# A change to a kernel

A Trainium2 kernel in Tile. Each change is traced through the code before it is run; then its result is given, and at the end why.

## The inputs

From the reference program:

~~~python
D_MODEL = 1024
BATCH = 1
SEQ = 1024
DEPTH = 2
N_AB_LAYERS = (DEPTH + 1) // 2
N_C_LAYERS = DEPTH // 2
RG_WIDTH = D_MODEL
RG_BLOCKS = 8
RG_BLOCK_DIM = RG_WIDTH // RG_BLOCKS
RG_CONV = 4
RG_C = 8.0
HG_WIDTH = D_MODEL
HG_HEAD_DIM = 128
HG_HEADS = HG_WIDTH // HG_HEAD_DIM
HG_CHUNK = 64
AB_IN_WIDTH = 2 * RG_WIDTH + 4 * HG_WIDTH
AB_MIX_WIDTH = RG_WIDTH + HG_WIDTH
AB_SPLITS = [RG_WIDTH, 2 * RG_WIDTH, 2 * RG_WIDTH + HG_WIDTH,
             2 * RG_WIDTH + 2 * HG_WIDTH, 2 * RG_WIDTH + 3 * HG_WIDTH]
RW_WIDTH = 2 * D_MODEL
RW_HEAD_DIM = 64
RW_HEADS = RW_WIDTH // RW_HEAD_DIM
RW_LORA = 64
RMS_EPS = 1e-6
GN_EPS = 64e-5
kernel_name = "hybrid_rglru_hgrn2_rwkv7_trunk"
_first_inputs = setup_inputs
_narrow_inputs = setup_inputs
~~~

The reference program's inputs, by name, type and shape:

~~~text
x: float32 [1, 1024, 1024]
ab_norm_g: float32 [1, 1024]
ab_w_in: float32 [1, 1024, 6144]
rg_conv_w: float32 [1, 4, 1024]
rg_conv_b: float32 [1, 1024]
rg_w_a: float32 [1, 8, 128, 128]
rg_b_a: float32 [1, 1024]
rg_w_x: float32 [1, 8, 128, 128]
rg_b_x: float32 [1, 1024]
rg_lambda: float32 [1, 1024]
hg_lb_logits: float32 [2, 1024]
hg_norm_g: float32 [1, 128]
ab_w_out: float32 [1, 2048, 1024]
c_norm_g: float32 [1, 1024]
c_mu: float32 [1, 6, 1024]
c_w_r: float32 [1, 1024, 2048]
c_w_k: float32 [1, 1024, 2048]
c_w_v: float32 [1, 1024, 2048]
c_w_g: float32 [1, 1024, 2048]
c_w0: float32 [1, 2048]
c_w1: float32 [1, 1024, 64]
c_w2: float32 [1, 64, 2048]
c_a0: float32 [1, 2048]
c_a1: float32 [1, 1024, 64]
c_a2: float32 [1, 64, 2048]
c_k_k: float32 [1, 2048]
c_k_a: float32 [1, 2048]
c_r_k: float32 [1, 32, 64]
c_lnx_g: float32 [1, 2048]
c_lnx_b: float32 [1, 2048]
c_w_o: float32 [1, 2048, 1024]
final_g: float32 [1024]
~~~

## The kernel

This version passes the check below. Parts that the changes do not touch are left out, as marked.

~~~python
import math
from contextlib import ExitStack
import concourse.bass as bass
import concourse.tile as tile
from concourse import mybir
from concourse.masks import make_identity
from concourse._compat import with_exitstack
F32 = mybir.dt.float32
F32R = mybir.dt.float32r
U32 = mybir.dt.uint32
AF = mybir.ActivationFunctionType
ALU = mybir.AluOpType
AX = mybir.AxisListType
PSUM = bass.MemoryType.PSUM
DRAM = bass.MemoryType.DRAM
P = 128
T = 1024
D = 1024
TH = 512
NK = D // P
NCH = TH // 64
NPAIR = 16
KAPPA = math.exp(-0.5)
@with_exitstack
def trunk_kernel(ctx: ExitStack, tc: tile.TileContext, I, out, dbg=None):
    nc = tc.nc
    V, S, G, PE = nc.vector, nc.scalar, nc.gpsimd, nc.tensor
    mult, add, sub = ALU.mult, ALU.add, ALU.subtract
    cp = ctx.enter_context(tc.tile_pool(name="cp", bufs=1))
    big = ctx.enter_context(tc.tile_pool(name="big", bufs=16))
    wp = ctx.enter_context(tc.tile_pool(name="wp", bufs=3))
    pp = ctx.enter_context(tc.tile_pool(name="pp", bufs=1, space=PSUM))
    dp = ctx.enter_context(tc.tile_pool(name="dp", bufs=1, space=DRAM))
    def pg(name):
        return pp.tile([P, 512], F32, tag="g", bufs=2, name=name)
    def pm(name):
        return pp.tile([P, 512], F32, tag="m", bufs=2, name=name)
    def pe_(name):
        return pp.tile([P, 512], F32, tag="e", bufs=1, name=name)
    def pq_(name):
        return pp.tile([P, 512], F32, tag="q", bufs=1, name=name)
    def ph_(name):
        return pp.tile([P, 512], F32, tag="h", bufs=1, name=name)
    def py_(name):
        return pp.tile([P, 512], F32, tag="y", bufs=1, name=name)
    def after(later, earlier):
        tc.add_manual_dep(later.ins, earlier.ins.name,
                          mybir.DependencyInfo(mybir.DependencyClass.NoSync, mybir.DependencyReason.DATA),
                          reason="order of activation tables")
    setup = ExitStack()
    tp = setup.enter_context(tc.tile_pool(name="tp", bufs=1))
    ident = cp.tile([P, P], F32, name="ident")
    make_identity(nc, ident)
    onesr = cp.tile([P, P], F32R, name="onesr")
    bdr = cp.tile([P, P], F32R, name="bdr")
    triu = cp.tile([P, P], F32, name="triu")
    rwm = cp.tile([P, P], F32, name="rwm")
    cols = cp.tile([P, 4], F32, name="cols")
# ... lines 59 to 62 left out
    sm64 = cp.tile([P, TH], F32, name="sm64")
# ... lines 64 to 67 left out
    strict = tp.tile([P, P], F32, name="strict")
# ... lines 69 to 75 left out
    tmpc = tp.tile([P, P], F32, name="tmpc")
# ... lines 77 to 80 left out
    cent = cp.tile([P, P], F32, name="cent")
    V.scalar_tensor_tensor(cent, tmpc, -1.0 / 64, ident, op0=mult, op1=add)
    groups = [
        [("ab_norm_g", 8), ("rg_conv_w", 32), ("rg_conv_b", 8), ("rg_b_a", 8), ("rg_b_x", 8),
# ... lines 85 to 89 left out
    for gi, grp in enumerate(groups):
        n = sum(r for _, r in grp)
        rows = tp.tile([P, P], F32, name=f"rows{gi}")
        r0 = 0
        for name, r in grp:
# ... lines 95 to 103 left out
            r0 += r
        ps = pm(f"prm_ps{gi}")
        PE.transpose(ps[:, :n], rows[:n, :], ident[:n, :n])
        pt = cp.tile([P, P], F32, name=f"prm{gi}")
        V.tensor_copy(pt[:, :n], ps[:, :n])
        r0 = 0
        for name, r in grp:
            prm[name] = pt[:, r0:r0 + r]
            r0 += r
    setup.close()
    lam = prm["rg_lambda"]
    small = cp.tile([P, 12, 8], F32, name="small")
    e_, y_, y2, hh, sp8, spn8, q0, q1, lb, omlb, q2, q3 = (small[:, i, :] for i in range(12))
    S.activation(e_, lam, AF.Abs)
    S.activation(e_, e_, AF.Exp, scale=-1.0)
    V.tensor_scalar(y_, e_, 2.0, None, op0=add)
    V.reciprocal(y_, y_)
    V.tensor_tensor(y_, y_, e_, op=mult)
    V.tensor_tensor(y2, y_, y_, op=mult)
    V.tensor_scalar(hh, y2, 1.0 / 17, 1.0 / 15, op0=mult, op1=add)
    for c in (13, 11, 9, 7, 5, 3, 1):
        V.tensor_tensor(hh, hh, y2, op=mult)
        V.tensor_scalar(hh, hh, 1.0 / c, None, op0=add)
    V.tensor_tensor(hh, hh, y_, op=mult)
    V.tensor_scalar(q0, lam, -1.0, 0.0, op0=mult, op1=ALU.max)
    V.scalar_tensor_tensor(q0, hh, 2.0, q0, op0=mult, op1=add)
    V.tensor_scalar(sp8, q0, 8.0, None, op0=mult)
# ... lines 131 to 137 left out
    V.tensor_tensor(q3, q3, q2, op=add)
    V.reciprocal(q3, q3)
    V.tensor_tensor(lb, q2, q3, op=mult)
    V.tensor_scalar(omlb, lb, -1.0, 1.0, op0=mult, op1=add)
    eye = cp.tile([P, 8, 32], F32, name="eye")
# ... lines 143 to 146 left out
    kam1 = cp.tile([P, 16], F32, name="kam1")
    V.tensor_scalar(kam1, prm["c_k_a"], -1.0, 1.0, op0=mult, op1=add)
    y0d = dp.tile([16, P, T], F32, name="y0d")
    h1d = dp.tile([T, D], F32, name="h1d")
    u1d = dp.tile([2, P, NK, TH], F32, name="u1d")
    rd = dp.tile([2, NPAIR, P, TH], F32, name="rd")
    gd = dp.tile([2, NPAIR, P, TH], F32, name="gd")
    y1d = dp.tile([16, P, T], F32, name="y1d")
    lod = dp.tile([2, 2, P, TH], F32, name="lod")
    def load_w(src, k, c, name):
        k2 = k // 2
        v = src.rearrange("(k p) c -> p k c", p=P)
        hs, ls = [], []
        for q in range(2):
            ks = slice(q * k2, (q + 1) * k2)
            st = wp.tile([P, k2, c], F32, tag="wst", bufs=2, name=f"wst_{name}")
            nc.sync.dma_start(st, v[:, ks])
            h, l = wsplit(st, k2, c, name)
            hs += [h[:, i] for i in range(k2)]
            ls += [l[:, i] for i in range(k2)]
        return hs, ls
    def wsplit(st, k2, c, name):
        h = wp.tile([P, k2, c], F32R, tag="wH", bufs=3, name=f"wH_{name}")
        l = wp.tile([P, k2, c], F32R, tag="wL", bufs=3, name=f"wL_{name}")
        G.tensor_scalar(h, st, 1.0, None, op0=mult)
        V.tensor_tensor(l, st, h.bitcast(F32), op=sub)
        return h, l
    def xtiles(name):
        return ([big.tile([P, TH], F32R, tag="xH", name=f"{name}H{k}") for k in range(NK)],
                [big.tile([P, TH], F32R, tag="xL", name=f"{name}L{k}") for k in range(NK)])
    def gemm(ps, w, xh, xl):
        h, l = w
        for k in range(NK):
            PE.matmul(ps, h[k], xh[k], start=(k == 0), stop=False)
            PE.matmul(ps, h[k], xl[k], start=False, stop=False)
            PE.matmul(ps, l[k], xh[k], start=False, stop=(k == NK - 1))
    def rms_rstd(pool, ss, n, width, name):
        v = pool.tile([P, n], F32, tag="rs_v", bufs=2, name=f"rsv_{name}")
        r = pool.tile([P, n], F32, tag="rs_r", bufs=2, name=f"rsr_{name}")
        t = pool.tile([P, n], F32, tag="rs_t", bufs=2, name=f"rst_{name}")
        V.tensor_scalar(v, ss, 1.0 / width, 1e-6, op0=mult, op1=add)
        S.activation(r, v, AF.Sqrt)
        V.reciprocal(r, r)
        V.tensor_tensor(t, r, r, op=mult)
        V.tensor_tensor(t, t, v, op=mult)
        V.tensor_scalar(t, t, -0.5, 1.5, op0=mult, op1=add)
        V.tensor_tensor(r, r, t, op=mult)
        return r
    def split(pool, x, shape, tag, name, bufs=2):
        h = pool.tile(shape, F32R, tag=tag + "h", bufs=bufs, name=f"{name}_h")
        l = pool.tile(shape, F32R, tag=tag + "l", bufs=bufs, name=f"{name}_l")
        S.copy(h, x)
        G.tensor_tensor(l, x, h.bitcast(F32), op=sub)
        return h, l
    def out_proj(hf, yd, W, finish):
        yH, yL = [], []
        for g in range(2):
            yh, yl = xtiles("y")
            yH += yh
            yL += yl
        for q in range(16):
            st = wp.tile([P, TH], F32, tag="wst", bufs=2, name="yst")
            nc.scalar.dma_start(st, yd[q, :, hf * TH:(hf + 1) * TH])
            S.copy(yH[q], st)
            V.tensor_tensor(yL[q], st, yH[q].bitcast(F32), op=sub)
        for dq in range(4):
            acc = [pg(f"acc{i}") for i in range(2)]
            for kp in range(4):
                wh, wl = load_w(W[kp * 512:(kp + 1) * 512, dq * 256:(dq + 1) * 256], 4, 256, "o")
                for j in range(4):
                    kt = kp * 4 + j
# ... lines 218 to 228 left out
    with tc.tile_pool(name="pre", bufs=1) as pre:
        for hf in range(2):
            ss = pre.tile([P, 4], F32, tag="ss", bufs=2, name=f"ss{hf}")
            xts = []
            for tb in range(4):
                xt = pre.tile([P, D], F32, tag="xt", bufs=6, name=f"xt{tb}")
                r0 = hf * TH + tb * P
                (nc.sync if tb % 2 else nc.scalar).dma_start(xt, x2[r0:r0 + P, :])
                jk = pre.tile([P, D], F32, tag="jk", bufs=2, name="jk")
# ... lines 238 to 254 left out
    w0 = l0.enter_context(tc.tile_pool(name="w0", bufs=1))
    def W0(tag, name=None, bufs=1, shape=(P, TH), dtype=F32):
        return w0.tile(list(shape), dtype, tag=tag, bufs=bufs, name=name or tag)
# ... lines 258 to 265 left out
    def wblock(c0, name):
        return load_w(Win[:, c0:c0 + P], NK, P, name)
# ... lines 268 to 276 left out
        for hf in range(2):
# ... lines 278 to 293 left out
        for hf in range(2):
# ... lines 295 to 327 left out
        for hf in range(2):
# ... lines 329 to 352 left out
        for hf in range(2):
# ... lines 354 to 357 left out
        wv = wblock(4096 + n * P, "v")
        vts = []
        for hf in range(2):
# ... lines 361 to 372 left out
        for hf in range(2):
# ... lines 374 to 431 left out
    with tc.tile_pool(name="e0", bufs=1) as e0:
        for hf in range(2):
            ht = e0.tile([P, 4, D], F32, tag="ht", bufs=1, name=f"ht{hf}")
            for tb in range(4):
                r0 = hf * TH + tb * P
                nc.scalar.dma_start(ht[:, tb, :], x2[r0:r0 + P, :])
            def fin0(tb, cs, acc):
                V.tensor_tensor(ht[:, tb, cs], acc, ht[:, tb, cs], op=add)
            out_proj(hf, y0d, I["ab_w_out"][0], fin0)
            ss = e0.tile([P, 4], F32, tag="ss", bufs=2, name=f"ss1{hf}")
            for tb in range(4):
                r0 = hf * TH + tb * P
                nc.sync.dma_start(h1d[r0:r0 + P, :], ht[:, tb, :])
                jk = e0.tile([P, D], F32, tag="jk", bufs=2, name="jk")
# ... lines 446 to 448 left out
            for tb in range(4):
                hh_ = e0.tile([P, D], F32, tag="hs", bufs=4, name=f"hs{tb}")
                V.tensor_scalar(hh_, ht[:, tb, :], rstd[:, tb:tb + 1], None, op0=mult)
                hs.append(hh_)
            for k in range(NK):
# ... lines 454 to 456 left out
                uk = e0.tile([P, TH], F32, tag="uk", bufs=3, name="uk")
                S.activation(uk, ps, AF.Copy, scale=prm["c_norm_g"][:, k:k + 1])
                nc.sync.dma_start(u1d[hf, :, k, :], uk)
    if dbg is not None and "h1" in dbg:
        nc.sync.dma_start(dbg["h1"], h1d)
        return
    sper = cp.tile([P, NPAIR, 64], F32, name="sper")
    def shifted(pool, hf, k, tu="u", td="dl"):
        u = pool.tile([P, TH + 1], F32, tag=tu, bufs=2 if tu == "u" else 1, name="u")
        nc.sync.dma_start(u[:, 1:], u1d[hf, :, k, :])
        if hf == 0:
            G.memset(u[:, 0:1], 0.0)
        else:
            nc.sync.dma_start(u[:, 0:1], u1d[0, :, k, TH - 1:TH])
        dl = pool.tile([P, TH], F32, tag=td, bufs=1, name="dl")
        G.tensor_tensor(dl, u[:, 0:TH], u[:, 1:TH + 1], op=sub)
        return u[:, 1:TH + 1], dl
    def mix(x, u, dl, i, k, xh, xl):
        V.scalar_tensor_tensor(x, dl, prm["c_mu"][:, i * 8 + k:i * 8 + k + 1], u, op0=mult, op1=add)
        S.copy(xh, x)
        G.tensor_tensor(xl, x, xh.bitcast(F32), op=sub)
    with tc.tile_pool(name="gr", bufs=1) as gr:
        ws = []
        for w1 in ("c_w1", "c_a1"):
            hs, ls = [], []
            v = I[w1][0].rearrange("(k p) c -> p k c", p=P)
            for q in range(2):
                st = wp.tile([P, 4, P], F32, tag="wst", bufs=2, name="l1st")
                for d in range(2):
                    nc.sync.dma_start(st[:, :, d * 64:(d + 1) * 64], v[:, q * 4:q * 4 + 4])
                h = gr.tile([P, 4, P], F32R, name=f"{w1}h{q}")
                l = gr.tile([P, 4, P], F32R, name=f"{w1}l{q}")
                S.copy(h, st)
                V.tensor_tensor(l, st, h.bitcast(F32), op=sub)
                hs += [h[:, i] for i in range(4)]
                ls += [l[:, i] for i in range(4)]
            ws.append((hs, ls))
        for hf in range(2):
            pss = [pm("lora"), pm("lora")]
            for k in range(NK):
                u, dl = shifted(gr, hf, k)
                for j, i in ((0, 1), (1, 4)):
                    xh = gr.tile([P, TH], F32R, tag="lxh", bufs=2, name="lxh")
                    xl = gr.tile([P, TH], F32R, tag="lxl", bufs=2, name="lxl")
                    mix(gr.tile([P, TH], F32, tag="xm", bufs=2, name="xm"), u, dl, i, k, xh, xl)
                    h, l = ws[j]
                    PE.matmul(pss[j], h[k], xh, start=(k == 0), stop=False)
                    PE.matmul(pss[j], h[k], xl, start=False, stop=False)
                    PE.matmul(pss[j], l[k], xh, start=False, stop=(k == NK - 1))
            for j, act in ((0, AF.Tanh), (1, AF.Copy)):
                f = gr.tile([P, TH], F32, tag="lf", bufs=2, name="lf")
                S.activation(f, pss[j], act)
                nc.sync.dma_start(lod[hf, j], f)
        for i, nm, W in ((5, "g", I["c_w_g"][0]), (0, "r", I["c_w_r"][0])):
            xs = []
            for hf in range(2):
                xh, xl = xtiles(nm)
                for k in range(NK):
                    u, dl = shifted(gr, hf, k)
                    x = gr.tile([P, TH], F32, tag="xm", bufs=2, name="xm")
                    mix(x, u, dl, i, k, xh[k], xl[k])
                xs.append((xh, xl))
            for p in range(NPAIR):
                w = load_w(W[:, p * P:(p + 1) * P], NK, P, nm)
                for hf in range(2):
                    ps = pg("gr")
                    gemm(ps, w, *xs[hf])
                    o = gr.tile([P, TH], F32, tag="gro", bufs=3, name="gro")
                    if nm == "g":
                        lact = S.activation(o, ps, AF.Sigmoid)
                        V.tensor_tensor(o, ps, o, op=mult)
                        nc.scalar.dma_start(gd[hf, p], o)
                    else:
                        S.copy(o, ps)
                        nc.scalar.dma_start(rd[hf, p], o)
    hr = (slice(0, 64), slice(64, 128))
    ur = (slice(64, 128), slice(0, 64))
    identr = cp.tile([P, P], F32R, name="identr")
    V.tensor_copy(identr, ident)
    id2r = cp.tile([P, 64], F32R, name="id2r")
    for h in range(2):
        V.tensor_copy(id2r[hr[h]], ident[hr[h], hr[h]])
    cw0n = cp.tile([P, 16], F32, name="cw0n")
    ca0n = cp.tile([P, 16], F32, name="ca0n")
    V.tensor_scalar(cw0n, prm["c_w0"], -1.0, None, op0=mult)
    V.tensor_scalar(ca0n, prm["c_a0"], -1.0, None, op0=mult)
    u1 = ctx.enter_context(ExitStack())
    w1p = u1.enter_context(tc.tile_pool(name="w1", bufs=1))
    def W1(tag, bufs=1, shape=(P, TH), dtype=F32, name=None):
        return w1p.tile(list(shape), dtype, tag=tag, bufs=bufs, name=name or tag)
    def ch(t, w=64):
        return t.rearrange("p (c t) -> p c t", t=w)
    xkv = {}
    lor = {}
    def stage_x(hf):
        xk, xv = xtiles("xk"), xtiles("xv")
        for k in range(NK):
            u, dl = shifted(w1p, hf, k, "lam", "sig")
            mix(W1("ysq", name="xm"), u, dl, 2, k, xk[0][k], xk[1][k])
            mix(W1("gt", name="xm"), u, dl, 3, k, xv[0][k], xv[1][k])
        fl = W1("lorl", dtype=F32R)
        res = []
        for j in range(2):
            f = W1("k", name="lf")
            nc.sync.dma_start(f, lod[hf, j])
            fh = W1(f"lorh{j}", dtype=F32R)
            S.copy(fh, f)
            V.tensor_tensor(fl[hr[j]], f[hr[j]], fh[hr[j]].bitcast(F32), op=sub)
            res.append(fh)
        lor[hf] = (res[0], res[1], fl)
        xkv[hf] = (xk, xv)
    def lora2(w2, p, hf, j):
        st = W1("l2st", shape=(P, P))
        for q in range(2):
            nc.scalar.dma_start(st[q * 64:(q + 1) * 64, :], w2[:, p * P:(p + 1) * P])
        hl = W1("l2hl", shape=(P, P), dtype=F32R)
        G.tensor_scalar(hl, st, 1.0, None, op0=mult)
        h2 = W1("l2h", shape=(P, P), dtype=F32R)
        G.tensor_scalar(h2[0:64], hl[0:64].bitcast(F32), 1.0, None, op0=mult)
        G.tensor_tensor(h2[64:128], st[64:128], hl[64:128].bitcast(F32), op=sub)
        ps = pe_("lora2")
        PE.matmul(ps, h2, lor[hf][j], start=True, stop=False)
        PE.matmul(ps, hl[hr[j]], lor[hf][2][hr[j]], start=False, stop=True)
        return ps
    tabs = S.preload_act_table_set("natural_log_exp_and_others")
    after(tabs, lact)
    def sigmoid(o, ps, nbias):
        e_ = S.activation(o, ps, AF.Exp, scale=-1.0, bias=nbias)
        after(e_, tabs)
        S.activation(o, o, AF.Ln, bias=1.0)
        S.activation(o, o, AF.Exp, scale=-1.0)
    def stage_g(u):
        hf, p = u["hf"], u["p"]
        cs = slice(p * P, (p + 1) * P)
        wk = load_w(I["c_w_k"][0][:, cs], NK, P, "k")
        pk = pg("pk")
        gemm(pk, wk, *xkv[hf][0])
        u["kr"] = W1("kr", bufs=2)
        S.copy(u["kr"], pk)
        wv = load_w(I["c_w_v"][0][:, cs], NK, P, "v")
        pv = pg("pv")
        gemm(pv, wv, *xkv[hf][1])
        u["vT"] = W1("vT", bufs=2)
        S.copy(u["vT"], pv)
    def halves(tag, bufs, shape):
        return [W1(tag, bufs=bufs, shape=shape) for _ in range(2)]
    def stage_a(u):
        hf, p = u["hf"], u["p"]
        pv1 = slice(p, p + 1)
        kr, vT = u["kr"], u["vT"]
        rt = W1("r")
        nc.scalar.dma_start(rt, rd[hf, p])
        bv = W1("bv", bufs=3)
        psw = lora2(I["c_w2"][0], p, hf, 0)
        sig = W1("sig")
        sigmoid(sig, psw, cw0n[:, pv1])
        psa = lora2(I["c_a2"][0], p, hf, 1)
        a = W1("a")
        sigmoid(a, psa, ca0n[:, pv1])
        V.tensor_tensor_scan(sig, sm64, sig, 0.0, op0=mult, op1=add)
        lamt = W1("lam", shape=(P, NCH, 65))
        G.memset(lamt[:, :, 0:1], 1.0)
        S.activation(lamt[:, :, 1:65], ch(sig), AF.Exp, scale=-KAPPA)
        lc = W1("lc", bufs=3, shape=(P, NCH))
        G.tensor_scalar(lc, lamt[:, :, 64], 1.0, None, op0=mult)
        li = sig
        S.activation(li, sig, AF.Exp, scale=KAPPA)
        k = W1("k")
        S.activation(k, a, AF.Identity, scale=prm["c_k_a"][:, pv1], bias=kam1[:, pv1])
        V.tensor_tensor(k, kr, k, op=mult)
        sq = bv
        S.activation(sq, kr, AF.Square, scale=prm["c_k_k"][:, pv1])
        sqh, sql = split2(sq, "sq")
        pn = pe_("pn")
        PE.matmul(pn, bdr, sqh, start=True, stop=False)
        PE.matmul(pn, bdr, sql, start=False, stop=True)
        V.tensor_scalar(sq, pn, 1e-24, None, op0=ALU.max)
        S.activation(sq, sq, AF.Ln)
        S.activation(sq, sq, AF.Exp, scale=-0.5)
        kk = kr
        V.scalar_tensor_tensor(kk, kr, prm["c_k_k"][:, pv1], sq, op0=mult, op1=mult)
        pt = W1("P", bufs=2, shape=(P, NCH, P))
        bk = W1("BK", shape=(P, NCH, P))
        V.scalar_tensor_tensor(pt[:, :, 0:64], ch(kk), -1.0, lamt[:, :, 0:64], op0=mult, op1=mult)
        V.tensor_tensor(pt[:, :, 64:128], ch(rt), lamt[:, :, 1:65], op=mult)
        G.tensor_tensor(kk, kk, a, op=mult)
        for h in range(2):
            G.tensor_tensor(bk[hr[h], :, h * 64:h * 64 + 64], ch(k)[hr[h]], ch(li)[hr[h]], op=mult)
            V.tensor_tensor(bk[hr[h], :, 64 - h * 64:128 - h * 64], ch(kk)[hr[h]], ch(li)[hr[h]], op=mult)
        V.scalar_tensor_tensor(rt, rt, prm["c_r_k"][:, pv1], k, op0=mult, op1=mult)
        bh, bl = split2(rt, "sq")
        pb = pe_("pb")
        PE.matmul(pb, bdr, bh, start=True, stop=False)
        PE.matmul(pb, bdr, bl, start=False, stop=True)
        V.tensor_tensor(bv, pb, vT, op=mult)
        uv = halves("uv", 5, (P, 2, 4, 64))
        pvt = pm("pvt")
        for c in range(NCH):
            for h in range(2):
                PE.matmul(pvt[hr[h], c * 64:(c + 1) * 64], vT[hr[h], c * 64:(c + 1) * 64], cent[hr[h], hr[h]],
                          start=True, stop=True, tile_position=(h * 64, h * 64))
        for q in range(2):
            for h in range(2):
                S.copy(uv[q][hr[h], h], pvt[hr[h], q * 256:(q + 1) * 256].rearrange("p (c v) -> p c v", v=64))
        am = halves("am", 5, (P, 2, 4, P))
        nd = dp.tile([2, 2, NCH, 32, 32], F32, tag="nd", bufs=2, name="nd")
        for q in range(2):
            for h in range(2):
                pa = pm("pa")
                for c in range(4):
                    PE.matmul(pa[:, c * P:(c + 1) * P], bk[hr[h], q * 4 + c, :], pt[hr[h], q * 4 + c, :],
                              start=True, stop=True)
                V.tensor_tensor(am[q][:, h], pa.rearrange("p (c t) -> p c t", t=P),
                                rwm.unsqueeze(1).broadcast_to([P, 4, P]), op=mult)
                for b in range(2):
                    r0 = ur[h].start + b * 32
                    nc.sync.dma_start(nd[h, b, q * 4:q * 4 + 4].rearrange("c m t -> m c t"),
                                      am[q][r0:r0 + 32, h, :, b * 32:(b + 1) * 32])
        nb = W1("nb", shape=(P, 32, 32))
        for g in range(4):
            nc.sync.dma_start(nb[g * 32:(g + 1) * 32], nd.rearrange("h b c m t -> (h b c) m t"))
        pat = pm("pat")
        for c in range(NCH):
            for h in range(2):
                PE.matmul(pat[ur[h], c * 64:(c + 1) * 64], pt[hr[h], c, 0:64], ident[hr[h], hr[h]],
                          start=True, stop=True, tile_position=(hr[h].start, ur[h].start))
        atm = W1("atm", bufs=2, shape=(P, NCH, 64))
        S.copy(atm.rearrange("p c k -> p (c k)"), pat)
        bkt = W1("bkt", bufs=2, shape=(P, 2, NCH, 64))
        for h in range(2):
            pbt = pm("pbt")
            for c in range(NCH):
                PE.transpose(pbt[:, c * 64:(c + 1) * 64], bk[hr[h], c, :], ident[hr[h], hr[h]])
            S.copy(bkt[:, h].rearrange("p c d -> p (c d)"), pbt)
        pr0 = pm("pr0")
        for c in range(NCH):
            for h in range(2):
                PE.matmul(pr0[ur[h], c * 64:(c + 1) * 64], am[c // 4][hr[h], h, c % 4, 0:64],
                          uv[c // 4][hr[h], h, c % 4, :], start=True, stop=True,
                          tile_position=(hr[h].start, ur[h].start))
        rs = W1("rs", bufs=2, shape=(P, NCH, 64))
        S.copy(rs.rearrange("p c v -> p (c v)"), pr0)
        u.update(pt=pt, am=am, bkt=bkt, atm=atm, uv=uv, bv=bv, nb=nb, lc=lc, rs=rs)
    def split2(x, tag):
        h = W1(tag + "h", dtype=F32R)
        l = W1(tag + "l", dtype=F32R)
        S.copy(h, x)
        G.tensor_tensor(l, x, h.bitcast(F32), op=sub)
        return h, l
    def stage_b(u):
        am, nb = u["am"], u["nb"]
        xd = dp.tile([2, 2, NCH, 32, 32], F32, tag="xd", bufs=2, name="xd")
        xi = W1("xi", shape=(P, 8, 32))
        G.tensor_scalar(xi, eye, 1.0, None, op0=mult)
        tmp = W1("itmp", shape=(P, 256))
        for m in range(0, 31):
            w = 31 - m
            n = m // 4 + 1
            t3 = tmp[:, 0:n * w].rearrange("p (i t) -> p i t", t=w)
            V.tensor_tensor(t3, xi[:, 0:n, m:m + 1].broadcast_to([P, n, w]),
                            nb[:, m:m + 1, m + 1:32].broadcast_to([P, n, w]), op=mult)
            V.tensor_tensor(xi[:, 0:n, m + 1:32], xi[:, 0:n, m + 1:32], t3, op=add)
        xt = W1("xt", shape=(P, NCH, 64))
        x1 = W1("x1", shape=(P, NCH, 32))
        for g in range(4):
            nc.sync.dma_start(xd.rearrange("h b c (s g) t -> g (h b c) s t", g=4)[g], xi[g * 32:(g + 1) * 32])
        for h in range(2):
            r0 = ur[h].start
            G.memset(xt[r0 + 32:r0 + 64, :, 0:32], 0.0)
            for b in range(2):
                nc.sync.dma_start(xt[r0 + b * 32:r0 + (b + 1) * 32, :, b * 32:(b + 1) * 32],
                                  xd[h, b].rearrange("c m t -> m c t"))
            V.transpose(x1[r0:r0 + 32].rearrange("p c t -> p (c t)"), xt[r0:r0 + 32, :, 0:32])
        pl = pq_("pl")
        for c in range(NCH):
            for h in range(2):
                r0 = ur[h].start
                ra, rb = slice(r0, r0 + 32), slice(r0 + 32, r0 + 64)
                PE.matmul(pl[rb, c * 32:c * 32 + 32], am[c // 4][ra, h, c % 4, 32:64], x1[ra, c, :],
                          start=True, stop=True, tile_position=(r0, r0 + 32))
        for h in range(2):
            rb = slice(ur[h].start + 32, ur[h].start + 64)
            S.copy(x1[rb].rearrange("p c t -> p (c t)"), pl[rb, 0:256])
        pl2 = pq_("pl2")
        for c in range(NCH):
            for h in range(2):
                r0 = ur[h].start
                ra, rb = slice(r0, r0 + 32), slice(r0 + 32, r0 + 64)
                PE.matmul(pl2[ra, c * 32:c * 32 + 32], x1[rb, c, :], xt[rb, c, 32:64], start=True, stop=True,
                          tile_position=(r0 + 32, r0))
        for h in range(2):
            ra = slice(ur[h].start, ur[h].start + 32)
            S.copy(xt[ra, :, 32:64], pl2[ra, 0:256].rearrange("p (c t) -> p c t", t=32))
        u["xt"] = xt
    def stage_s(u):
        hf, p = u["hf"], u["p"]
        xt, lc, pt, am, bkt, atm, uv, rs = (u[n_] for n_ in ("xt", "lc", "pt", "am", "bkt", "atm", "uv", "rs"))
        def cs(c):
            return slice(c * 64, c * 64 + 64)
        p1 = pq_("p1")
        for c in range(NCH):
            for h in range(2):
                PE.matmul(p1[ur[h], cs(c)], xt[ur[h], c, :], atm[ur[h], c, :], start=True, stop=True,
                          tile_position=(ur[h].start, ur[h].start))
        t1 = W1("t1", shape=(P, NCH, 64))
        S.copy(t1.rearrange("p c k -> p (c k)"), p1)
        p0 = pq_("p0")
        for c in range(NCH):
            for h in range(2):
                PE.matmul(p0[ur[h], cs(c)], xt[ur[h], c, :], rs[ur[h], c, :], start=True, stop=True,
                          tile_position=(ur[h].start, ur[h].start))
        for q in range(2):
            V.tensor_copy(uv[q][ur[0], 0], p0[ur[0], q * 256:(q + 1) * 256].rearrange("p (c v) -> p c v", v=64))
            S.copy(uv[q][ur[1], 1], p0[ur[1], q * 256:(q + 1) * 256].rearrange("p (c v) -> p c v", v=64))
        p2 = pq_("p2")
        mi = PE.matmul(p2, identr, id2r.unsqueeze(1).broadcast_to([P, NCH, 64]), start=True, stop=False,
                       skip_group_check=True)
        for c in range(NCH):
            for h in range(2):
                m_ = PE.matmul(p2[hr[h], cs(c)], t1[ur[h], c, :], bkt[ur[h], h, c, :], start=False, stop=True,
                               tile_position=(ur[h].start, hr[h].start), skip_group_check=True)
                after(m_, mi)
        gm = W1("gm", shape=(P, NCH, 64))
        S.copy(gm.rearrange("p c k -> p (c k)"), p2)
        p3 = pq_("p3")
        for c in range(NCH):
            for h in range(2):
                PE.matmul(p3[hr[h], cs(c)], t1[ur[h], c, :], am[c // 4][ur[h], h, c % 4, 64:128], start=True,
                          stop=True, tile_position=(ur[h].start, hr[h].start))
        rp = W1("rp", shape=(P, NCH, 64))
        V.tensor_tensor(rp, p3.rearrange("p (c t) -> p c t", t=64), pt[:, :, 64:128], op=add)
        ph = ph_("ph")
        f = [None, None]
        for c in range(NCH):
            for h in range(2):
                m_ = PE.matmul(ph[hr[h], cs(c)], bkt[:, h, c, :], uv[c // 4][:, h, c % 4, :], start=(c == 0),
                               stop=False, skip_group_check=True)
                if c == 0:
                    f[h] = m_
                else:
                    after(m_, f[h])
        sts = W1("sts", shape=(P, NCH, 64))
        st = None if hf == 0 else sper[:, p, :]
        sl = []
        for c in range(NCH):
            sl.append(st)
            last = c == NCH - 1
            if last and hf == 1:
                break
            if st is not None:
                for h in range(2):
                    PE.matmul(ph[hr[h], cs(c)], gm[hr[h], c, :], st[hr[h], :], start=False, stop=True,
                              tile_position=(hr[h].start, hr[h].start), skip_group_check=True)
            nst = sper[:, p, :] if last else sts[:, c, :]
            V.tensor_scalar(nst, ph[:, cs(c)], lc[:, c:c + 1], None, op0=mult)
            st = nst
        py = py_("py")
        f = [None, None]
        for c in range(NCH):
            for h in range(2):
                m_ = PE.matmul(py[hr[h], cs(c)], uv[c // 4][:, h, c % 4, :], am[c // 4][:, h, c % 4, 64:128],
                               start=(c == 0), stop=False, skip_group_check=True)
                if c == 0:
                    f[h] = m_
                else:
                    after(m_, f[h])
        for c in range(NCH):
            if sl[c] is not None:
                for h in range(2):
                    PE.matmul(py[hr[h], cs(c)], sl[c][hr[h], :], rp[hr[h], c, :], start=False, stop=True,
                              tile_position=(hr[h].start, hr[h].start), skip_group_check=True)
        u["py"] = py
    def stage_n(u):
        hf, p = u["hf"], u["p"]
        pv1 = slice(p, p + 1)
        py = u["py"]
        gt = W1("gt")
        nc.scalar.dma_start(gt, gd[hf, p])
        ysq = W1("ysq")
        S.activation(ysq, py, AF.Square)
        yh, yl = split2(ysq, "sq")
        pvr = pq_("pvr")
        PE.matmul(pvr, bdr, yh, start=True, stop=False)
        PE.matmul(pvr, bdr, yl, start=False, stop=True)
        S.activation(ysq, pvr, AF.Ln, scale=1.0 / 64, bias=epsgn)
        S.activation(ysq, ysq, AF.Exp, scale=-0.5)
        V.tensor_tensor(ysq, py, ysq, op=mult)
        V.scalar_tensor_tensor(ysq, ysq, prm["c_lnx_g"][:, pv1], u["bv"], op0=mult, op1=add)
        V.scalar_tensor_tensor(gt, ysq, prm["c_lnx_b"][:, pv1], gt, op0=add, op1=mult)
        nc.sync.dma_start(y1d[p, :, hf * TH:(hf + 1) * TH], gt)
    units = [dict(hf=hf, p=p) for hf in range(2) for p in range(NPAIR)]
    n = len(units)
    for s in range(-3, n + 1):
# ... lines 850 to 856 left out
            stage_a(units[s + 2])
        if s + 3 < n:
            if units[s + 3]["p"] == 0:
                stage_x(units[s + 3]["hf"])
            stage_g(units[s + 3])
    u1.close()
    with tc.tile_pool(name="fp", bufs=1) as fp:
        fgb = fp.tile([P, D], F32, name="fgb")
        nc.sync.dma_start(fgb, I["final_g"].rearrange("(o d) -> o d", o=1).broadcast_to([P, D]))
        for hf in range(2):
            ht = fp.tile([P, 4, D], F32, tag="hf", bufs=2, name="hf")
            nc.scalar.dma_start(ht, h1d[hf * TH:(hf + 1) * TH, :].rearrange("(b p) d -> p b d", p=P))
            def fin1(tb, c_, acc):
                V.tensor_tensor(ht[:, tb, c_], acc, ht[:, tb, c_], op=add)
            out_proj(hf, y1d, I["c_w_o"][0], fin1)
            ss = fp.tile([P, 4], F32, tag="ssf", bufs=2, name="ssf")
            for tb in range(4):
                jk = fp.tile([P, D], F32, tag="jk", bufs=2, name="jkf")
# ... lines 875 to 880 left out
_INS = ["x", "ab_norm_g", "ab_w_in", "rg_conv_w", "rg_conv_b", "rg_w_a", "rg_b_a", "rg_w_x", "rg_b_x",
        "rg_lambda", "hg_lb_logits", "hg_norm_g", "ab_w_out", "c_norm_g", "c_mu", "c_w_r", "c_w_k", "c_w_v",
        "c_w_g", "c_w0", "c_w1", "c_w2", "c_a0", "c_a1", "c_a2", "c_k_k", "c_k_a", "c_r_k", "c_lnx_g",
        "c_lnx_b", "c_w_o", "final_g"]
_OUTS = [((1, 1024, 1024), "float32")]
def kernel(**inputs):
# ... lines 887 to 893 left out
    for name in _INS:
        a = _np.ascontiguousarray(inputs[name])
        arrays[f"in_{name}_dram"] = a
        args[name] = nc.dram_tensor(f"in_{name}_dram", a.shape, _mybir.dt.from_np(a.dtype), kind="ExternalInput").ap()
    shape, dtype = _OUTS[0]
    o = nc.dram_tensor("out_0_dram", shape, _mybir.dt.from_np(_np.dtype(dtype)), kind="ExternalOutput").ap()
    with _tile.TileContext(nc, schedule_with_timeline_sim=True) as tc:
        trunk_kernel(tc, args, o)
    r = _run(nc, [arrays], core_ids=[0])
    return r.results[0]["out_0_dram"]
~~~

## The check

Each version is built for the chip and then run in the instruction-level simulator with its race detector on. The run must end, and the outputs must be finite and agree with the reference within bounds. A version can fail by a data race, a semaphore race, a deadlock, NaN or inf, wrong values, a read of memory that it has not written, or a refusal by the build. The simulator fills memory that was never written with NaN and refuses most reads of bytes that still belong to an earlier tile. Tile gives a tile its slot at its first write; tiles of one tag take their slots in the order in which the code first writes them, while other ready work may be reordered; a deadlock over slots is found when the kernel is built. The race detector takes semaphore waits and drains, with what follows from them, as order. Queue order serves between TensorE's matmuls and transposes, except in the row-tile case below; on another engine it does not order a compute instruction's write after an earlier compute instruction's read, whatever the distance. It also counts as data races, when nothing orders them, two engines on one PSUM bank and 32-partition quadrant, reads included; two matmuls from different row tiles of one tiling mode into one bank and quadrant; and two Pool instructions in which different Q7 cores both read or both write the same 16 partitions, the cores being counted from each operand's start partition. A wait on an engine's compute instruction covers its earlier compute instructions. Most reads of SBUF or PSUM bytes last written under another tensor's name are refused, padding included.

## Change 1, to the kernel above

~~~diff
--- before.py
+++ after.py
@@ -21,24 +21,26 @@
 NCH = TH // 64
 NPAIR = 16
 KAPPA = math.exp(-0.5)
+GB = 1
 @with_exitstack
 def trunk_kernel(ctx: ExitStack, tc: tile.TileContext, I, out, dbg=None):
     nc = tc.nc
     V, S, G, PE = nc.vector, nc.scalar, nc.gpsimd, nc.tensor
     mult, add, sub = ALU.mult, ALU.add, ALU.subtract
     cp = ctx.enter_context(tc.tile_pool(name="cp", bufs=1))
-    big = ctx.enter_context(tc.tile_pool(name="big", bufs=16))
     wp = ctx.enter_context(tc.tile_pool(name="wp", bufs=3))
+    bigs = ExitStack()
+    big = [bigs.enter_context(tc.tile_pool(name="big", bufs=16))]
     pp = ctx.enter_context(tc.tile_pool(name="pp", bufs=1, space=PSUM))
     dp = ctx.enter_context(tc.tile_pool(name="dp", bufs=1, space=DRAM))
     def pg(name):
-        return pp.tile([P, 512], F32, tag="g", bufs=2, name=name)
+        return pp.tile([P, 512], F32, tag="g", bufs=GB, name=name)
     def pm(name):
         return pp.tile([P, 512], F32, tag="m", bufs=2, name=name)
     def pe_(name):
         return pp.tile([P, 512], F32, tag="e", bufs=1, name=name)
     def pq_(name):
-        return pp.tile([P, 512], F32, tag="q", bufs=1, name=name)
+        return pp.tile([P, 512], F32, tag="q", bufs=2, name=name)
     def ph_(name):
         return pp.tile([P, 512], F32, tag="h", bufs=1, name=name)
     def py_(name):
@@ -151,6 +153,7 @@
     u1d = dp.tile([2, P, NK, TH], F32, name="u1d")
     rd = dp.tile([2, NPAIR, P, TH], F32, name="rd")
     gd = dp.tile([2, NPAIR, P, TH], F32, name="gd")
+    vd = dp.tile([2, NPAIR, P, TH], F32, name="vd")
     y1d = dp.tile([16, P, T], F32, name="y1d")
     lod = dp.tile([2, 2, P, TH], F32, name="lod")
     def load_w(src, k, c, name):
@@ -172,8 +175,8 @@
         V.tensor_tensor(l, st, h.bitcast(F32), op=sub)
         return h, l
     def xtiles(name):
-        return ([big.tile([P, TH], F32R, tag="xH", name=f"{name}H{k}") for k in range(NK)],
-                [big.tile([P, TH], F32R, tag="xL", name=f"{name}L{k}") for k in range(NK)])
+        return ([big[0].tile([P, TH], F32R, tag="xH", name=f"{name}H{k}") for k in range(NK)],
+                [big[0].tile([P, TH], F32R, tag="xL", name=f"{name}L{k}") for k in range(NK)])
     def gemm(ps, w, xh, xl):
         h, l = w
         for k in range(NK):
@@ -507,7 +510,7 @@
                 f = gr.tile([P, TH], F32, tag="lf", bufs=2, name="lf")
                 S.activation(f, pss[j], act)
                 nc.sync.dma_start(lod[hf, j], f)
-        for i, nm, W in ((5, "g", I["c_w_g"][0]), (0, "r", I["c_w_r"][0])):
+        for i, nm, W in ((5, "g", I["c_w_g"][0]), (0, "r", I["c_w_r"][0]), (3, "v", I["c_w_v"][0])):
             xs = []
             for hf in range(2):
                 xh, xl = xtiles(nm)
@@ -528,7 +531,7 @@
                         nc.scalar.dma_start(gd[hf, p], o)
                     else:
                         S.copy(o, ps)
-                        nc.scalar.dma_start(rd[hf, p], o)
+                        nc.scalar.dma_start((rd if nm == "r" else vd)[hf, p], o)
     hr = (slice(0, 64), slice(64, 128))
     ur = (slice(64, 128), slice(0, 64))
     identr = cp.tile([P, P], F32R, name="identr")
@@ -540,7 +543,9 @@
     ca0n = cp.tile([P, 16], F32, name="ca0n")
     V.tensor_scalar(cw0n, prm["c_w0"], -1.0, None, op0=mult)
     V.tensor_scalar(ca0n, prm["c_a0"], -1.0, None, op0=mult)
+    bigs.close()
     u1 = ctx.enter_context(ExitStack())
+    big[0] = u1.enter_context(tc.tile_pool(name="big1", bufs=8))
     w1p = u1.enter_context(tc.tile_pool(name="w1", bufs=1))
     def W1(tag, bufs=1, shape=(P, TH), dtype=F32, name=None):
         return w1p.tile(list(shape), dtype, tag=tag, bufs=bufs, name=name or tag)
@@ -549,22 +554,21 @@
     xkv = {}
     lor = {}
     def stage_x(hf):
-        xk, xv = xtiles("xk"), xtiles("xv")
+        xk = xtiles("xk")
         for k in range(NK):
-            u, dl = shifted(w1p, hf, k, "lam", "sig")
+            u, dl = shifted(w1p, hf, k, "lam", "a")
             mix(W1("ysq", name="xm"), u, dl, 2, k, xk[0][k], xk[1][k])
-            mix(W1("gt", name="xm"), u, dl, 3, k, xv[0][k], xv[1][k])
         fl = W1("lorl", dtype=F32R)
         res = []
         for j in range(2):
-            f = W1("k", name="lf")
+            f = W1("gt", name="lf")
             nc.sync.dma_start(f, lod[hf, j])
             fh = W1(f"lorh{j}", dtype=F32R)
             S.copy(fh, f)
             V.tensor_tensor(fl[hr[j]], f[hr[j]], fh[hr[j]].bitcast(F32), op=sub)
             res.append(fh)
         lor[hf] = (res[0], res[1], fl)
-        xkv[hf] = (xk, xv)
+        xkv[hf] = xk
     def lora2(w2, p, hf, j):
         st = W1("l2st", shape=(P, P))
         for q in range(2):
@@ -590,25 +594,21 @@
         cs = slice(p * P, (p + 1) * P)
         wk = load_w(I["c_w_k"][0][:, cs], NK, P, "k")
         pk = pg("pk")
-        gemm(pk, wk, *xkv[hf][0])
-        u["kr"] = W1("kr", bufs=2)
+        gemm(pk, wk, *xkv[hf])
+        u["kr"] = W1("kr", bufs=3)
         S.copy(u["kr"], pk)
-        wv = load_w(I["c_w_v"][0][:, cs], NK, P, "v")
-        pv = pg("pv")
-        gemm(pv, wv, *xkv[hf][1])
-        u["vT"] = W1("vT", bufs=2)
-        S.copy(u["vT"], pv)
     def halves(tag, bufs, shape):
         return [W1(tag, bufs=bufs, shape=shape) for _ in range(2)]
     def stage_a(u):
         hf, p = u["hf"], u["p"]
         pv1 = slice(p, p + 1)
-        kr, vT = u["kr"], u["vT"]
+        kr = u["kr"]
+        vb = W1("vb")
+        nc.scalar.dma_start(vb, vd[hf, p])
         rt = W1("r")
         nc.scalar.dma_start(rt, rd[hf, p])
-        bv = W1("bv", bufs=3)
         psw = lora2(I["c_w2"][0], p, hf, 0)
-        sig = W1("sig")
+        sig = W1("sig", bufs=2)
         sigmoid(sig, psw, cw0n[:, pv1])
         psa = lora2(I["c_a2"][0], p, hf, 1)
         a = W1("a")
@@ -617,14 +617,14 @@
         lamt = W1("lam", shape=(P, NCH, 65))
         G.memset(lamt[:, :, 0:1], 1.0)
         S.activation(lamt[:, :, 1:65], ch(sig), AF.Exp, scale=-KAPPA)
-        lc = W1("lc", bufs=3, shape=(P, NCH))
+        lc = W1("lc", bufs=4, shape=(P, NCH))
         G.tensor_scalar(lc, lamt[:, :, 64], 1.0, None, op0=mult)
         li = sig
         S.activation(li, sig, AF.Exp, scale=KAPPA)
-        k = W1("k")
+        k = W1("k", bufs=2)
         S.activation(k, a, AF.Identity, scale=prm["c_k_a"][:, pv1], bias=kam1[:, pv1])
         V.tensor_tensor(k, kr, k, op=mult)
-        sq = bv
+        sq = W1("sqa")
         S.activation(sq, kr, AF.Square, scale=prm["c_k_k"][:, pv1])
         sqh, sql = split2(sq, "sq")
         pn = pe_("pn")
@@ -635,7 +635,7 @@
         S.activation(sq, sq, AF.Exp, scale=-0.5)
         kk = kr
         V.scalar_tensor_tensor(kk, kr, prm["c_k_k"][:, pv1], sq, op0=mult, op1=mult)
-        pt = W1("P", bufs=2, shape=(P, NCH, P))
+        pt = W1("P", bufs=3, shape=(P, NCH, P))
         bk = W1("BK", shape=(P, NCH, P))
         V.scalar_tensor_tensor(pt[:, :, 0:64], ch(kk), -1.0, lamt[:, :, 0:64], op0=mult, op1=mult)
         V.tensor_tensor(pt[:, :, 64:128], ch(rt), lamt[:, :, 1:65], op=mult)
@@ -648,16 +648,8 @@
         pb = pe_("pb")
         PE.matmul(pb, bdr, bh, start=True, stop=False)
         PE.matmul(pb, bdr, bl, start=False, stop=True)
-        V.tensor_tensor(bv, pb, vT, op=mult)
-        uv = halves("uv", 5, (P, 2, 4, 64))
-        pvt = pm("pvt")
-        for c in range(NCH):
-            for h in range(2):
-                PE.matmul(pvt[hr[h], c * 64:(c + 1) * 64], vT[hr[h], c * 64:(c + 1) * 64], cent[hr[h], hr[h]],
-                          start=True, stop=True, tile_position=(h * 64, h * 64))
-        for q in range(2):
-            for h in range(2):
-                S.copy(uv[q][hr[h], h], pvt[hr[h], q * 256:(q + 1) * 256].rearrange("p (c v) -> p c v", v=64))
+        bv = W1("bv", bufs=4)
+        V.tensor_tensor(bv, pb, vb, op=mult)
         am = halves("am", 5, (P, 2, 4, P))
         nd = dp.tile([2, 2, NCH, 32, 32], F32, tag="nd", bufs=2, name="nd")
         for q in range(2):
@@ -680,23 +672,15 @@
             for h in range(2):
                 PE.matmul(pat[ur[h], c * 64:(c + 1) * 64], pt[hr[h], c, 0:64], ident[hr[h], hr[h]],
                           start=True, stop=True, tile_position=(hr[h].start, ur[h].start))
-        atm = W1("atm", bufs=2, shape=(P, NCH, 64))
+        atm = W1("atm", bufs=3, shape=(P, NCH, 64))
         S.copy(atm.rearrange("p c k -> p (c k)"), pat)
-        bkt = W1("bkt", bufs=2, shape=(P, 2, NCH, 64))
+        bkt = W1("bkt", bufs=3, shape=(P, 2, NCH, 64))
         for h in range(2):
             pbt = pm("pbt")
             for c in range(NCH):
                 PE.transpose(pbt[:, c * 64:(c + 1) * 64], bk[hr[h], c, :], ident[hr[h], hr[h]])
             S.copy(bkt[:, h].rearrange("p c d -> p (c d)"), pbt)
-        pr0 = pm("pr0")
-        for c in range(NCH):
-            for h in range(2):
-                PE.matmul(pr0[ur[h], c * 64:(c + 1) * 64], am[c // 4][hr[h], h, c % 4, 0:64],
-                          uv[c // 4][hr[h], h, c % 4, :], start=True, stop=True,
-                          tile_position=(hr[h].start, ur[h].start))
-        rs = W1("rs", bufs=2, shape=(P, NCH, 64))
-        S.copy(rs.rearrange("p c v -> p (c v)"), pr0)
-        u.update(pt=pt, am=am, bkt=bkt, atm=atm, uv=uv, bv=bv, nb=nb, lc=lc, rs=rs)
+        u.update(pt=pt, am=am, bkt=bkt, atm=atm, bv=bv, nb=nb, lc=lc)
     def split2(x, tag):
         h = W1(tag + "h", dtype=F32R)
         l = W1(tag + "l", dtype=F32R)
@@ -705,6 +689,25 @@
         return h, l
     def stage_b(u):
         am, nb = u["am"], u["nb"]
+        vT = W1("vT")
+        nc.scalar.dma_start(vT, vd[u["hf"], u["p"]])
+        uv = halves("uv", 4, (P, 2, 4, 64))
+        pvt = pq_("pvt")
+        for c in range(NCH):
+            for h in range(2):
+                PE.matmul(pvt[hr[h], c * 64:(c + 1) * 64], vT[hr[h], c * 64:(c + 1) * 64], cent[hr[h], hr[h]],
+                          start=True, stop=True, tile_position=(h * 64, h * 64))
+        for q in range(2):
+            for h in range(2):
+                S.copy(uv[q][hr[h], h], pvt[hr[h], q * 256:(q + 1) * 256].rearrange("p (c v) -> p c v", v=64))
+        pr0 = pq_("pr0")
+        for c in range(NCH):
+            for h in range(2):
+                PE.matmul(pr0[ur[h], c * 64:(c + 1) * 64], am[c // 4][hr[h], h, c % 4, 0:64],
+                          uv[c // 4][hr[h], h, c % 4, :], start=True, stop=True,
+                          tile_position=(hr[h].start, ur[h].start))
+        rs = W1("rs", bufs=2, shape=(P, NCH, 64))
+        S.copy(rs.rearrange("p c v -> p (c v)"), pr0)
         xd = dp.tile([2, 2, NCH, 32, 32], F32, tag="xd", bufs=2, name="xd")
         xi = W1("xi", shape=(P, 8, 32))
         G.tensor_scalar(xi, eye, 1.0, None, op0=mult)
@@ -716,7 +719,7 @@
             V.tensor_tensor(t3, xi[:, 0:n, m:m + 1].broadcast_to([P, n, w]),
                             nb[:, m:m + 1, m + 1:32].broadcast_to([P, n, w]), op=mult)
             V.tensor_tensor(xi[:, 0:n, m + 1:32], xi[:, 0:n, m + 1:32], t3, op=add)
-        xt = W1("xt", shape=(P, NCH, 64))
+        xt = W1("xt", bufs=2, shape=(P, NCH, 64))
         x1 = W1("x1", shape=(P, NCH, 32))
         for g in range(4):
             nc.sync.dma_start(xd.rearrange("h b c (s g) t -> g (h b c) s t", g=4)[g], xi[g * 32:(g + 1) * 32])
@@ -747,7 +750,7 @@
         for h in range(2):
             ra = slice(ur[h].start, ur[h].start + 32)
             S.copy(xt[ra, :, 32:64], pl2[ra, 0:256].rearrange("p (c t) -> p c t", t=32))
-        u["xt"] = xt
+        u.update(xt=xt, uv=uv, rs=rs)
     def stage_s(u):
         hf, p = u["hf"], u["p"]
         xt, lc, pt, am, bkt, atm, uv, rs = (u[n_] for n_ in ("xt", "lc", "pt", "am", "bkt", "atm", "uv", "rs"))
@@ -795,7 +798,7 @@
                     f[h] = m_
                 else:
                     after(m_, f[h])
-        sts = W1("sts", shape=(P, NCH, 64))
+        sts = W1("sts", bufs=2, shape=(P, NCH, 64))
         st = None if hf == 0 else sper[:, p, :]
         sl = []
         for c in range(NCH):
@@ -860,6 +863,7 @@
                 stage_x(units[s + 3]["hf"])
             stage_g(units[s + 3])
     u1.close()
+    big[0] = ctx.enter_context(tc.tile_pool(name="big2", bufs=16))
     with tc.tile_pool(name="fp", bufs=1) as fp:
         fgb = fp.tile([P, D], F32, name="fgb")
         nc.sync.dma_start(fgb, I["final_g"].rearrange("(o d) -> o d", o=1).broadcast_to([P, D]))
~~~

### Trace

1. Diff in order.
 - `GB = 1`; `big` becomes a one-element list in its own stack `bigs`, opened after `wp`.
 - PSUM tag "g" goes from 2 to 1 slot and tag "q" from 1 to 2.
 - New DRAM tile `vd`, 2×16×[128,512].
 - `xtiles` reads `big[0]`.
 - The gr loop gets a third entry "v" with mu row 3, stored to `vd`.
 - `bigs.close()`, then pool `big1` with 8 slots per tag.
 - `stage_x` drops xv; the delta goes to tag "a", and the lora load goes to "gt".
 - `stage_g` drops the v gemm; `kr` gets 3 slots.
 - `stage_a` loads `vb` and drops pvt, uv, pr0 and rs. Slot counts rise: sig 2, lc 4, k 2, P 3, bv 4, atm 3, bkt 3; new tag `sqa`.
 - `stage_b` loads `vT` and makes uv (4 slots), pvt and pr0 (tag "q") and rs; xt 2.
 - `sts` 2; pool `big2` with 16 slots before the final projection.

2. PSUM total. Before: g 2, m 2, e 1, q 1, h 1, y 1, which is 8 banks. After: 1+2+1+2+1+1 = 8. The Trainium skill's PSUM page gives 8 banks of 2 KiB per partition, and each tile here is 512 fp32, one bank. The space is legal.

3. Space in SBUF around `w1`, in KiB per partition.
 - Growth: kr +2, vb +2, sig +2, k +2, sqa +2, P +4, bv +2, atm +2, bkt +4, xt +2, sts +2, which is +26.
 - Shrinkage: uv 5 to 4 slots of 2 KiB, −2; vT 2 to 1, −2. The net is +22, and lc adds 32 bytes.
 - `big` at 16 slots × 2 tags × 2 KiB was 64, and `big1` is 32, so −32. The phase falls by about 10 KiB against a version that fitted. The gr and fp phases keep 16-slot pools, so they do not grow.

4. Who calls `pg`, now with one slot? `stage_g` takes a single `pk`, which `S.copy(u["kr"], pk)` drains. The gr loop takes one `ps` per (p, hf). For "g" it is read by the Sigmoid and then by `V.tensor_tensor(o, ps, o, op=mult)`; otherwise by `S.copy(o, ps)`. Each is finished before the next in code order needs the slot, so those merely serialise.

5. `out_proj` has `acc = [pg(f"acc{i}") for i in range(2)]` outside `for kp in range(4)`. Does it need both tiles live together? A dq covers 256 output columns, and `fin0(tb, cs, acc)` is called for four token blocks of 128 rows. That is 4×256 = 1024 fp32 per partition, exactly two banks, so both tiles must hold sums. The contraction runs over `kt = kp * 4 + j`, 0 to 15, and so over all four kp. The matmul and finish lines are left out (218 to 228), but this structure is printed.

6. Trip dq=0, kp=0, hf=0 with one "g" slot. acc0 takes the slot at its first write. The first write of acc1 must wait for acc0's release, and that release depends on every access of acc0, its kt=15 matmul and its evacuation among them.

7. Could the scheduler run all of acc0's matmuls first and acc1's afterwards? `load_w(..., 4, 256, "o")` makes k2 = 2, hence two `wH` and two `wL` tiles per kp, each tag with `bufs=3`. For kp=0 slots 0 and 1 fill. For kp=1 the first tile takes slot 2, and the second needs the slot of kp=0's first tile. That tile is also read by acc1's kp=0 matmuls, which are waiting for the "g" slot. So kp=1's second weight tile cannot be written, acc0 cannot reach kt=3·4+3, and acc0 is never released. The cycle is: acc1 waits on acc0's release, acc0's later matmuls wait on weight slots, and those slots wait on acc1's matmuls. Reordering ready work cannot break it.

8. Is a different slot count in force for these tiles? `pg` passes `bufs=GB`, and `GB` is set once to 1, with no printed later rebind and no hunk touching `out_proj`. Both calls, `fin0` after layer 0 and `fin1` at the end, take this path. The layer-0 blocks are left out and may use "g" too; no conclusion is drawn from them.

9. Remaining places. `vd` is written per (hf, p) in the gr "v" pass by `nc.scalar.dma_start((rd if nm == "r" else vd)[hf, p], o)`, before any read in `stage_a` or `stage_b`; all 32 blocks are covered, and Tile's dependency tracking supplies the wait. The mu index `i * 8 + k` with i = 3 matches the removed `mix(..., 3, k, ...)`.

10. Sharing of "sig", "a", "gt" and "k". `shifted` now uses td="a" with `bufs=1`, matching `a = W1("a")`. The lora f in "gt" matches stage_n's `gt = W1("gt")`. No tag is given two slot counts.

11. The "q" ring in `stage_b`: pvt, pr0, pl, pl2, each drained by `S.copy` before the one two places later is first written. In `stage_s` p1, p0, p2 and p3 are drained likewise. `pr0` reads rows `hr[h]` of uv, written by the copies of pvt; rows `ur[h]` are filled in `stage_s` before ph reads all 128. Row tiles in pvt and pr0 land in disjoint column halves: h=0 and h=1 write different quadrants. No collision arises.

12. `kk = kr` rewrites kr in place, and bv is now its own tile, written after `pb`. `sq` no longer aliases it. Values look preserved.

13. Weighing. The restructuring of v, uv and rs traces clean, and space falls. The single "g" slot against two accumulators held across the kp loop is a cycle on every schedule, met when the first `out_proj` is scheduled, before anything is simulated. The forecast is a slot deadlock found at build; the only reserve is the unseen inner lines of `out_proj`.

Verdict before the run: it deadlocks (chance of passing: 4 in 100).

### Result

The version deadlocked.

~~~text
DeadlockException: Deadlock detected!
Tile ht1_6613 (needed by I-6614, InstDMACopy from kernel.py::440) is waiting for a slot of tag 'ht' of pool 'e0' (bufs=1); all of that tag's slots are held by ht0_5433.
Tile acc1_5535 (needed by I-5554, InstMatmult from kernel.py::224) is waiting for a slot of tag 'g' of pool 'pp' (bufs=1); all of that tag's slots are held by acc0_5534.
Tile wst_o_5662 (needed by I-5663, InstDMACopy from kernel.py::166) is waiting for a slot of tag 'wst' of pool 'wp' (bufs=2); all of that tag's slots are held by wst_o_5602, wst_o_5656.
Tile wH_o_5604 (needed by I-5606, InstTensorScalarPtr from kernel.py::174) is waiting for a slot of tag 'wH' of pool 'wp' (bufs=3); all of that tag's slots are held by wH_o_5538, wH_o_5544, wH_o_5598.
If the tiles on a line above must be live at the same time, raise bufs= for their tag or give some of them another tag.
  line 904, in kernel: with _tile.TileContext(nc, schedule_with_timeline_sim=True) as tc:
~~~

## Trying a fix

Steps 5 to 7 found this: acc1_5535 waits for tag 'g' (bufs=1), held by acc0_5534; wH_o_5604 waits for one of three held 'wH' slots. `out_proj` needs two accumulator slots; tag "q", already raised to 2, supplies them inside the eight banks.

~~~diff
--- before.py
+++ after.py
@@ -214,5 +214,5 @@
             V.tensor_tensor(yL[q], st, yH[q].bitcast(F32), op=sub)
         for dq in range(4):
-            acc = [pg(f"acc{i}") for i in range(2)]
+            acc = [pq_(f"acc{i}") for i in range(2)]
             for kp in range(4):
                 wh, wl = load_w(W[kp * 512:(kp + 1) * 512, dq * 256:(dq + 1) * 256], 4, 256, "o")
~~~

Both accumulators can be live across all four kp, so the weight slots come free; the waits on 'ht' and 'wst' should follow. PSUM stays at eight banks and SBUF is unchanged. The printed "q" users are drained before or after each `out_proj`. acc0_5534 holding the only "g" slot shows that earlier "g" tiles were released. The reserve is a fault hidden later in the pipeline: left-out stage order, slot counts or a race there. Chance of passing: 87 in 100.

The patched version passed the check.

The pass confirms that a second slot for the accumulators removes the whole deadlock and that no other fault stopped the check; the patched version was not run on a chip. The patch cures the fault and keeps every line of the change. The last `out_proj` now shares tag "q" with `pvr` and the other "q" tiles, so its accumulators wait for those slots.

## Why change 1 failed

A tag needs as many slots as it has tiles that must hold data together. The check gives that a slot is taken at first write. That it returns only after all accesses to its tile is inferred, and the holders in the message fit it. Before the change, tag "g" had `bufs=2`, one slot for each accumulator of `out_proj`, so no weight tile was held by matmuls that could not start.

On a chip. The build stops while the instructions are being ordered, so no program exists and nothing reaches a chip.

The trace in hindsight. Steps 5 to 7 decided it, and the result bears them out.

Step 11 is false where it says "p1, p0, p2 and p3 are drained likewise", meaning by `S.copy`: p3 is read by `V.tensor_tensor(rp, ...)`, and half of p0 by `V.tensor_copy`. The q order is unharmed, and the patched version passes with it.

Step 7's "also read by acc1's kp=0 matmuls" and step 5's four `fin0` calls rest on left-out lines of `out_proj`; step 13 admits that reserve, and the listed wH holders support step 7. The first result also places the failure in the first `out_proj`, through pool 'e0'.

To carry over. When a change lowers the slot count of a shared PSUM tag, list every caller of its helper and count the tiles that must be live together, such as accumulators held across a loop that also recycles weight slots.
